# First layer's pre-mix normalisation: how the high parts of the scaled and shifted activations are produced, and the waits around them

A Trainium2 kernel in raw Bass, reviewed for correctness before it was run.

## The reference

~~~python
import jax, jax.numpy as jnp
from jax import lax
import numpy as np
D_MODEL = 1024
BATCH = 1
SEQ = 128
DEPTH = 2
DEC_BATCH = 1
DEC_SEQ = 256
PAST_LEN = 128
GRID_W = 64
N_HEADS = 8
QK_NOPE = 64
QK_ROPE = 32
QK_DIM = QK_NOPE + QK_ROPE
V_DIM = 64
Q_LORA = 384
KV_LORA = 256
ROPE_THETA = 10000.0
Q_BLOCK = 128
LRU_WIDTH = 1024
LRU_BLOCKS = 8
LRU_BW = LRU_WIDTH // LRU_BLOCKS
CONV_W = 4
LRU_C = 8.0
FF_HIDDEN = -(-8 * D_MODEL // (3 * 256)) * 256
N_MOD = 6
EPS = 1e-6
OFF_KV = Q_LORA
OFF_KR = OFF_KV + KV_LORA
OFF_LX = OFF_KR + QK_ROPE
OFF_LG = OFF_LX + LRU_WIDTH
OFF_MG = OFF_LG + LRU_WIDTH
IN_COLS = OFF_MG + 2 * D_MODEL
kernel_name = "hybrid_mla_rglru_diffusion_step"
def rms_norm(x, g):
    xf = x.astype(jnp.float32)
    y = xf * lax.rsqrt(jnp.mean(xf * xf, axis=-1, keepdims=True) + EPS)
    return (y * g.astype(jnp.float32)).astype(x.dtype)
def axial_rope_tables(n_tokens):
    rows = n_tokens // GRID_W
    row = jnp.repeat(jnp.arange(rows, dtype=jnp.float32), GRID_W)
    col = jnp.tile(jnp.arange(GRID_W, dtype=jnp.float32), rows)
    n_freq = QK_ROPE // 4
    inv = ROPE_THETA ** (-jnp.arange(n_freq, dtype=jnp.float32) / n_freq)
    ang = jnp.concatenate([row[:, None] * inv, col[:, None] * inv], axis=-1)
    return jnp.cos(ang), jnp.sin(ang)
def apply_rope(x, cos, sin):
    half = QK_ROPE // 2
    x1 = x[..., :half].astype(jnp.float32)
    x2 = x[..., half:].astype(jnp.float32)
    return jnp.concatenate([x1 * cos - x2 * sin, x1 * sin + x2 * cos], axis=-1).astype(x.dtype)
def attend(q, k, v):
    b, lq, h, dk = q.shape
    nb = lq // Q_BLOCK
    qb = jnp.swapaxes(q.reshape(b, nb, Q_BLOCK, h, dk), 0, 1)
    scale = dk ** -0.5
    def block(qi):
        s = jnp.einsum("bqhd,bkhd->bhqk", qi, k, preferred_element_type=jnp.float32) * scale
        p = jax.nn.softmax(s, axis=-1).astype(v.dtype)
        return jnp.einsum("bhqk,bkhd->bqhd", p, v)
    o = lax.map(block, qb)
    return jnp.swapaxes(o, 0, 1).reshape(b, lq, h * v.shape[-1])
def centred_conv(x, w, b):
    L = x.shape[1]
    xp = jnp.pad(x, ((0, 0), (CONV_W // 2, CONV_W - 1 - CONV_W // 2), (0, 0)))
    out = b
    for t in range(CONV_W):
        out = out + xp[:, t:t + L] * w[t]
    return out
def block_diag(x, w, b):
    bsz, L, _ = x.shape
    y = jnp.einsum("blnd,nde->blne", x.reshape(bsz, L, LRU_BLOCKS, LRU_BW), w)
    return y.reshape(bsz, L, LRU_WIDTH) + b
def rg_lru_direction(x, w_rg, b_rg, w_ig, b_ig, lam, h0, reverse):
    r = jax.nn.sigmoid(block_diag(x, w_rg, b_rg).astype(jnp.float32))
    i = jax.nn.sigmoid(block_diag(x, w_ig, b_ig).astype(jnp.float32))
    log_a = -LRU_C * jax.nn.softplus(-lam.astype(jnp.float32)) * r
    a = jnp.exp(log_a)
    u = jnp.sqrt(-jnp.expm1(2.0 * log_a)) * i * x.astype(jnp.float32)
    def step(h, au):
        a_t, u_t = au
        h = a_t * h + u_t
        return h, h
    h_last, hs = lax.scan(step, h0.astype(jnp.float32),
                          (jnp.swapaxes(a, 0, 1), jnp.swapaxes(u, 0, 1)), reverse=reverse)
    return jnp.swapaxes(hs, 0, 1), h_last
def mixer(h, p, latent, ckv_ctx, krope_ctx, hf0, hb0):
    b, L, _ = h.shape
    proj = h @ p["w_in"]
    q_lat = proj[..., :OFF_KV]
    kv_lat = proj[..., OFF_KV:OFF_KR]
    k_rope = proj[..., OFF_KR:OFF_LX]
    lru_x = proj[..., OFF_LX:OFF_LG]
    lru_gate = proj[..., OFF_LG:OFF_MG]
    merge = proj[..., OFF_MG:]
    q = (rms_norm(q_lat, p["g_q"]) @ p["w_q_up"]).reshape(b, L, N_HEADS, QK_DIM)
    q_nope, q_rope = q[..., :QK_NOPE], q[..., QK_NOPE:]
    ckv = rms_norm(kv_lat, p["g_kv"])
    if latent:
        cos, sin = axial_rope_tables(L)
        q_rope = apply_rope(q_rope, cos[:, None, :], sin[:, None, :])
        k_rope = apply_rope(k_rope, cos, sin)
        ckv_keys = jnp.concatenate([ckv, ckv_ctx.astype(ckv.dtype)], axis=1)
        krope_keys = jnp.concatenate([k_rope, krope_ctx.astype(k_rope.dtype)], axis=1)
    else:
        ckv_keys, krope_keys = ckv, k_rope
    lk = ckv_keys.shape[1]
    kv = (ckv_keys @ p["w_kv_up"]).reshape(b, lk, N_HEADS, QK_NOPE + V_DIM)
    k = jnp.concatenate([kv[..., :QK_NOPE],
                         jnp.broadcast_to(krope_keys[:, :, None, :], (b, lk, N_HEADS, QK_ROPE))], axis=-1)
    v = kv[..., QK_NOPE:]
    q = jnp.concatenate([q_nope, q_rope], axis=-1)
    y_mla = attend(q, k, v) @ p["w_o_mla"]
    xc = centred_conv(lru_x, p["conv_w"], p["conv_b"])
    hf_seq, hf = rg_lru_direction(xc, p["w_rg"][0], p["b_rg"][0], p["w_ig"][0], p["b_ig"][0],
                                  p["lru_lambda"][0], hf0, False)
    hb_seq, hb = rg_lru_direction(xc, p["w_rg"][1], p["b_rg"][1], p["w_ig"][1], p["b_ig"][1],
                                  p["lru_lambda"][1], hb0, True)
    y_lru = ((hf_seq + hb_seq).astype(h.dtype) * jax.nn.gelu(lru_gate)) @ p["w_o_lru"]
    gates = jax.nn.sigmoid(merge.astype(jnp.float32)).astype(h.dtype)
    y = (gates[..., :D_MODEL] * y_mla + gates[..., D_MODEL:] * y_lru) @ p["w_out"]
    return y, ckv, k_rope, hf, hb
def swiglu(h, p):
    gu = h @ p["w_ffn_in"]
    return (jax.nn.silu(gu[..., :FF_HIDDEN]) * gu[..., FF_HIDDEN:]) @ p["w_ffn_out"]
def layer(x, mod, p, latent, ckv_ctx, krope_ctx, hf0, hb0):
    sh1, sc1, g1, sh2, sc2, g2 = jnp.split(mod, N_MOD, axis=-1)
    h = rms_norm(x, p["g_pre_mix"]) * (1.0 + sc1) + sh1
    y, ckv, krope, hf, hb = mixer(h, p, latent, ckv_ctx, krope_ctx, hf0, hb0)
    x = x + g1 * rms_norm(y, p["g_post_mix"])
    h = rms_norm(x, p["g_pre_ffn"]) * (1.0 + sc2) + sh2
    x = x + g2 * rms_norm(swiglu(h, p), p["g_post_ffn"])
    return x, ckv, krope, hf, hb
def setup_inputs(seed: int = 0) -> dict:
    key = jax.random.key(seed)
    ks = jax.random.split(key, 40)
    def nrm(k, shape, scale):
        return jax.random.normal(k, shape, jnp.float32) * scale
    a0 = jax.random.uniform(ks[30], (DEPTH, 2, LRU_WIDTH), jnp.float32, 0.9, 0.999)
    s0 = a0 ** (1.0 / LRU_C)
    lam = jnp.log(s0) - jnp.log1p(-s0)
    return {
        "x_prompt": nrm(ks[0], (BATCH, SEQ, D_MODEL), 1.0),
        "x_sample": nrm(ks[1], (DEC_BATCH, DEC_SEQ, D_MODEL), 1.0),
        "cache_ckv": nrm(ks[2], (DEC_BATCH, DEPTH, PAST_LEN, KV_LORA), 1.0),
        "cache_krope": nrm(ks[3], (DEC_BATCH, DEPTH, PAST_LEN, QK_ROPE), 1.0),
        "state_lru_fwd": nrm(ks[4], (DEC_BATCH, DEPTH, LRU_WIDTH), 0.5),
        "state_lru_bwd": nrm(ks[5], (DEC_BATCH, DEPTH, LRU_WIDTH), 0.5),
        "c": nrm(ks[6], (DEC_BATCH, D_MODEL), 1.0),
        "c_ctx": nrm(ks[7], (D_MODEL,), 1.0),
        "w_mod": nrm(ks[8], (DEPTH, D_MODEL, N_MOD * D_MODEL), 0.5 * D_MODEL ** -0.5),
        "b_mod": nrm(ks[9], (DEPTH, N_MOD * D_MODEL), 0.1),
        "g_pre_mix": 1.0 + nrm(ks[10], (DEPTH, D_MODEL), 0.05),
        "g_post_mix": 1.0 + nrm(ks[11], (DEPTH, D_MODEL), 0.05),
        "g_pre_ffn": 1.0 + nrm(ks[12], (DEPTH, D_MODEL), 0.05),
        "g_post_ffn": 1.0 + nrm(ks[13], (DEPTH, D_MODEL), 0.05),
        "w_in": nrm(ks[14], (DEPTH, D_MODEL, IN_COLS), D_MODEL ** -0.5),
        "g_q": 1.0 + nrm(ks[15], (DEPTH, Q_LORA), 0.05),
        "w_q_up": nrm(ks[16], (DEPTH, Q_LORA, N_HEADS * QK_DIM), Q_LORA ** -0.5),
        "g_kv": 1.0 + nrm(ks[17], (DEPTH, KV_LORA), 0.05),
        "w_kv_up": nrm(ks[18], (DEPTH, KV_LORA, N_HEADS * (QK_NOPE + V_DIM)), KV_LORA ** -0.5),
        "w_o_mla": nrm(ks[19], (DEPTH, N_HEADS * V_DIM, D_MODEL), (N_HEADS * V_DIM) ** -0.5),
        "conv_w": nrm(ks[20], (DEPTH, CONV_W, LRU_WIDTH), CONV_W ** -0.5),
        "conv_b": nrm(ks[21], (DEPTH, LRU_WIDTH), 0.02),
        "w_rg": nrm(ks[22], (DEPTH, 2, LRU_BLOCKS, LRU_BW, LRU_BW), LRU_BW ** -0.5),
        "b_rg": nrm(ks[23], (DEPTH, 2, LRU_WIDTH), 0.1),
        "w_ig": nrm(ks[24], (DEPTH, 2, LRU_BLOCKS, LRU_BW, LRU_BW), LRU_BW ** -0.5),
        "b_ig": nrm(ks[25], (DEPTH, 2, LRU_WIDTH), 0.1),
        "lru_lambda": lam,
        "w_o_lru": nrm(ks[26], (DEPTH, LRU_WIDTH, D_MODEL), LRU_WIDTH ** -0.5),
        "w_out": nrm(ks[27], (DEPTH, D_MODEL, D_MODEL), D_MODEL ** -0.5),
        "w_ffn_in": nrm(ks[28], (DEPTH, D_MODEL, 2 * FF_HIDDEN), D_MODEL ** -0.5),
        "w_ffn_out": nrm(ks[29], (DEPTH, FF_HIDDEN, D_MODEL), FF_HIDDEN ** -0.5),
    }
def reference(x_prompt, x_sample, cache_ckv, cache_krope, state_lru_fwd, state_lru_bwd, c, c_ctx,
              w_mod, b_mod, g_pre_mix, g_post_mix, g_pre_ffn, g_post_ffn, w_in, g_q, w_q_up, g_kv,
              w_kv_up, w_o_mla, conv_w, conv_b, w_rg, b_rg, w_ig, b_ig, lru_lambda, w_o_lru, w_out,
              w_ffn_in, w_ffn_out):
    def params(l):
        return {"g_pre_mix": g_pre_mix[l], "g_post_mix": g_post_mix[l], "g_pre_ffn": g_pre_ffn[l],
                "g_post_ffn": g_post_ffn[l], "w_in": w_in[l], "g_q": g_q[l], "w_q_up": w_q_up[l],
                "g_kv": g_kv[l], "w_kv_up": w_kv_up[l], "w_o_mla": w_o_mla[l], "conv_w": conv_w[l],
                "conv_b": conv_b[l], "w_rg": w_rg[l], "b_rg": b_rg[l], "w_ig": w_ig[l], "b_ig": b_ig[l],
                "lru_lambda": lru_lambda[l], "w_o_lru": w_o_lru[l], "w_out": w_out[l],
                "w_ffn_in": w_ffn_in[l], "w_ffn_out": w_ffn_out[l]}
    x = x_prompt
    bp = x_prompt.shape[0]
    zeros_state = jnp.zeros((bp, LRU_WIDTH), jnp.float32)
    ckvs, kropes, hfs, hbs = [], [], [], []
    for l in range(DEPTH):
        mod_ctx = jax.nn.silu(c_ctx) @ w_mod[l] + b_mod[l]
        x, ckv, krope, hf, hb = layer(x, mod_ctx, params(l), False, None, None, zeros_state, zeros_state)
        ckvs.append(ckv)
        kropes.append(krope)
        hfs.append(hf)
        hbs.append(hb)
    y_prompt = x
    new_ckv = jnp.stack(ckvs, axis=1).astype(x_prompt.dtype)
    new_krope = jnp.stack(kropes, axis=1).astype(x_prompt.dtype)
    new_lru_fwd = jnp.stack(hfs, axis=1).astype(x_prompt.dtype)
    new_lru_bwd = jnp.stack(hbs, axis=1).astype(x_prompt.dtype)
    x = x_sample
    for l in range(DEPTH):
        mod_lat = (jax.nn.silu(c) @ w_mod[l] + b_mod[l])[:, None, :]
        x, _, _, _, _ = layer(x, mod_lat, params(l), True, cache_ckv[:, l], cache_krope[:, l],
                              state_lru_fwd[:, l], state_lru_bwd[:, l])
    y_sample = x
    return (y_prompt, y_sample, new_ckv, new_krope, new_lru_fwd, new_lru_bwd)
_drawn_inputs = setup_inputs
def setup_inputs(seed=0):
    import zlib
    import numpy as np
    out = dict(_drawn_inputs(seed))
    spreads = {}
    factors = {'cache_ckv': 4.0, 'cache_krope': 7.963, 'g_post_ffn': 2.8, 'g_q': 8.0, 'b_rg': 3.504}
    for name, (base, spread) in spreads.items():
        noise = np.random.default_rng([zlib.crc32(name.encode()), seed]).standard_normal(out[name].shape)
        drawn = base * np.exp(spread * noise) if base else spread * noise
        out[name] = __import__('jax').numpy.asarray(drawn.astype(out[name].dtype))
    for name, factor in factors.items():
        out[name] = (out[name] * factor).astype(out[name].dtype)
    return out
~~~

## The kernel before

This version passed the check below.

Parts that the change does not touch are left out, as marked.

~~~python
from contextlib import ExitStack
import numpy as np
import concourse.bass as bass
from concourse import mybir
P = 128
D = 1024
DEPTH = 2
PAST = 128
HEADS = 8
NOPE, ROPE, VD = 64, 32, 64
QK = NOPE + ROPE
QL, KVL = 384, 256
LRU = 1024
FF = 2816
NMOD = 6
GRID_W = 64
EPS = 1e-6
TP, TS = 128, 256
T = TP + TS
TK = T + PAST
C = D // P
FC = FF // P
QC, KC = QL // P, KVL // P
OFF_KV = QL
OFF_KR = OFF_KV + KVL
OFF_LX = OFF_KR + ROPE
OFF_LG = OFF_LX + LRU
OFF_MG = OFF_LG + LRU
SCALE = float(QK) ** -0.5
TINY = 1e-30
F = mybir.dt.float32
FR = mybir.dt.float32r
ALU = mybir.AluOpType
ACT = mybir.ActivationFunctionType
AX = mybir.AxisListType
EXP_LN = "natural_log_exp_and_others"
GROUPS = ((0, slice(0, TP)), (1, slice(TP, T)))
ROWS_A = {}
ROWS_B = {}
# ... lines 40 to 47 left out
NA = sum(k for _, k in ROWS_A.values())
NB = sum(k for _, k in ROWS_B.values())
MODS = ((6, "qk", "st_qkv"), (7, "gg1", "small"), (8, "m2a", "outs"), (9, "m1a", "outs"), (4, "m1b", None), (5, "ol1", None))
SUMMED = (10, 0, 2)
LATE = (6, 8)
EARLY = 4
SUM_AT = {(f"fi{1 + q * 5 // 4 // 4}", q * 5 // 4 % 4): ((EARLY, *SUMMED)[q // C], q % C) for q in range(4 * C)}
SUM_AT.update({("fo", 4 + q): (LATE[q // C], q % C) for q in range(2 * C)})
HOSTED = {host: r for r, host, _ in MODS}
PARTIAL = {r: i % 2 for i, (r, _, _) in enumerate(MODS)}
GAINS = {"mix": (4, 5), "ffn": (10, 11)}
TILES = (1, 2, 0)
NEXT = range(4)
FIRST = ((0, 2), (1, 3))
# ... lines 62 to 64 left out
def plan_loads():
    loads = []
    def mod(r, quarters):
        for i in quarters:
            loads.append(Load(("mod", r), 2, 512, False, [("rows", "w_mod", 2 * i, 2, r * 512, 512, 0)]))
# ... lines 70 to 118 left out
LOADS = plan_loads()
RAW = 3
SPL = 5
MODR = 2
SPLIT = [n for n, x in enumerate(LOADS) if x.split]
MODL = [n for n, x in enumerate(LOADS) if not x.split]
SIDX = {n: i for i, n in enumerate(SPLIT)}
MIDX = {n: i for i, n in enumerate(MODL)}
assert len(SPLIT) % RAW == 0 and len(SPLIT) % SPL == 0 and len(MODL) % MODR == 0, (len(LOADS), len(SPLIT))
def of_job(job):
    return [n for n, x in enumerate(LOADS) if x.job == job]
def pieces(load, dst, src):
    size = load.kc * load.cols
    if load.job[:2] not in ("qn", "kv"):
# ... lines 133 to 156 left out
def program(nc, A, plan):
    new_plan = {}
    with ExitStack() as ctx:
        def sb(name, shape, dt=F):
            return ctx.enter_context(nc.sbuf_tensor(name, shape, dt))
        def sem(name):
            return ctx.enter_context(nc.semaphore(name))
# ... lines 164 to 176 left out
        REGION = 2 * FC * T * 4
# ... lines 178 to 228 left out
        TB = T * 4
# ... lines 230 to 259 left out
        TURNED = slice(NOPE, QK)
# ... lines 261 to 263 left out
        ROWS = {which: [nc.alloc_sbuf_tensor_at(f"{name}_{which}", [P, 2, P], F, offset=at + 1024 * i)
                        for i, name in enumerate(("gain_bias", "gain_post", "gain_row"))]
                for which, at in (("mix", arena_at + keys_at), ("ffn", act_at))}
        GAIN = {"mix": gain_mix, "ffn": gain_ffn}
# ... lines 268 to 270 left out
        EARLY_ROWS = [region(f"early_{name}", 36 * TB + 8 * D + 1024 * i, [P, 2, P])
                      for i, name in enumerate(("gain_bias", "gain_post", "gain_row"))]
        late_sums = nc.alloc_sbuf_tensor_at("late_mod_sums", [P, 2, D], F, offset=act_at + 4096)
        gain_rows_out = nc.dram_tensor("gain_rows_out", [2 * DEPTH, 2, D], F, kind="Internal").ap()
# ... lines 275 to 280 left out
        ps = [ctx.enter_context(nc.psum_tensor(f"bank{i}", [P, 512], F)) for i in range(8)]
# ... lines 282 to 291 left out
        PE, AC, VE, GP = tensor_done, scalar_done, vector_done, gpsimd_done
# ... lines 293 to 367 left out
        def _(sp):
# ... lines 369 to 381 left out
            for l in range(DEPTH):
# ... lines 383 to 385 left out
                def vector_rows(l):
# ... lines 387 to 389 left out
                    for dst, rows in ((rows_a, ROWS_A), (rows_b, ROWS_B)):
                        for name, (r0, k) in rows.items():
# ... lines 392 to 396 left out
                            else:
                                src = src[l:l + 1, :].rearrange("a (n p) -> (a n) p", p=P)
                            sp.dma_start(dst[r0:r0 + k, :], src).then_inc(*rows_full.step(by=16))
                    rows_full.also("all", layer=l)
                def gain_inputs(which):
# ... lines 402 to 476 left out
                for n, load in enumerate(LOADS):
# ... lines 478 to 516 left out
                    for part in load.parts:
# ... lines 518 to 523 left out
                        else:
                            _, name, d, n0, o = part
                            dst = slot[:, o:o + 256].rearrange("p (n e) -> p n e", e=P)
                            src = A[name][l:l + 1, d, n0:n0 + 2, :, :]
                            sp.dma_start(dst, src.rearrange("a n k e -> k (a n) e")).then_inc(*full.step(by=16))
                    full.also("load", n)
            for a in TILES:
# ... lines 531 to 573 left out
        def _(pe):
# ... lines 575 to 591 left out
            for l in range(DEPTH):
# ... lines 593 to 595 left out
                def banks_free(job):
                    for (s, *label), prev in reads_before(job):
                        pe.wait_ge(*at(s, *label, prev=prev))
                def split_job(job, high, low, ready=None, ready_high=None, groups=None, after=None, between=None, bank_free=None):
                    if bank_free is None:
                        banks_free(job)
# ... lines 602 to 692 left out
                def gain_sums(which, job):
# ... lines 694 to 710 left out
                    ins.then_inc(*PE.step("gain_sums", which))
                def token_job(job, high, low, ready, after, begin_b, behind_first=None):
                    loads = of_job(job)
                    pairs = len(loads) // 2
# ... lines 715 to 758 left out
                def turn_first(lp, pre, job):
# ... lines 760 to 771 left out
                    for c in range(4):
                        if c < 2:
                            pe.wait_ge(*atp(VE, "sample", pre, c))
                        turned(atp, pre, job, c, (0,), "turned", layer=lp)
                    turn_next(lp, pre, job, 4)
                def turn_next(lp, pre, job, c):
                    atp = in_layer(lp)
                    pe.wait_ge(*atp(VE, "hfull", pre, c - (4 if c < 6 else 2)))
                    turned(atp, pre, job, c, TILES, "turned", layer=lp)
                def turn_between(lp, pre, job, places):
# ... lines 782 to 785 left out
                def first_product(half, i):
                    r = FIRST[half][i]
                    pe.wait_ge(start_mod[r], 16)
                    if half == 1:
                        pe.wait_ge(*at(AC, "moved", 2 + i))
                    o = ps[(2, 4)[half] + i]
                    for k in range(C):
# ... lines 793 to 814 left out
                if l == 0:
# ... lines 816 to 825 left out
                    def late_turned(c):
                        pe.wait_ge(*at(AC, "moved", (c - 4, c - 2)[c > 5]))
                        first_turned(at, c, range(3), "turned")
                    late_turned(4)
# ... lines 830 to 1047 left out
                def attention_steps(first):
# ... lines 1049 to 1057 left out
                    return between
                split_job("ol0", hh, hl, ready=(VE, "lru_low"), ready_high=(AC, "lru_high"), between=attention_steps(0))
                attention_step(12)
                split_job("ol1", hh, hl, between=attention_steps(13), bank_free=(VE, "mix_lru"))
                merged_first()
                split_job("om1", oh, ol)
                token_job("wo", hh, hl, "mix_low", {0: lambda: gain_sums("mix", "wo")} if l == 0 else {}, lambda: pe.wait_ge(*at(VE, "mix", 5)))
                turn_first(l, "ffn", "wo")
                for j in range(FC // 2):
                    split_job(f"fi{j}", hh, hl, ready=(VE, "h", "ffn") if j == 0 else None, ready_high=(AC, "hh", "ffn"),
                              between=turn_between(l, "ffn", "wo", {3: (5,), 11: (6,), 15: (7,)}) if j == 0 else None,
                              after={1: early_sums_out} if j == 5 and l + 1 < DEPTH else None)
                def output_sums():
                    gain_sums("ffn", "fo")
# ... lines 1072 to 1078 left out
        def _(ac):
# ... lines 1080 to 1086 left out
            for l in range(DEPTH):
# ... lines 1088 to 1090 left out
                def highs(job, i, ahead=0, layer=l):
                    upto = layer * len(SPLIT) + SIDX[of_job(job)[i]] + ahead
                    while made[0] <= upto:
# ... lines 1094 to 1098 left out
                        for high, w in pieces(LOADS[n], wh[m % SPL], raw[m % RAW]):
                            nc.scalar.activation(high, w, ACT.Copy).then_inc(*AC.step())
                        AC.also("high", n, layer=lm)
                        made[0] += 1
                def square(src, col, *label, layer=l):
                    if used[0] >= 3:
                        ac.wait_ge(AC.sem, used[1][-3])
                    nc.scalar.activation(squares_out[used[0] % 3], src, ACT.Square, accum_out=ss[:, col:col + 1]
                                         ).then_inc(*AC.step(*label, layer=layer))
                    used[0] += 1
                    used[1].append(AC.count)
                def sum_bias(col, bias):
                    ac.wait_ge(*last(l, AC))
                    nc.scalar.activation(ss[:, bias:bias + 1], ss[:, col:col + 1], ACT.Identity, scale=1.0 / D, bias=epsc[:, 0:1]
                                         ).then_inc(*AC.step())
                def root(col, bias, out, *label, layer=l):
                    ac.wait_ge(*last(l, AC))
                    nc.scalar.activation(ss[:, out:out + 1], ss[:, col:col + 1], ACT.Ln, scale=1.0 / D, bias=ss[:, bias:bias + 1]
                                         ).then_inc(*AC.step())
                    ac.wait_ge(*last(l, AC))
                    nc.scalar.activation(ss[:, out:out + 1], ss[:, out:out + 1], ACT.Exp, scale=-0.5).then_inc(*AC.step(*label, layer=layer))
                def y_square(job, post, a, h):
                    ac.wait_ge(*at(PE, job, a, h))
                    square(token_bank(job, a, h)[:, :], 2 * a + h, "ysq", post, a, h)
                    if h == 0:
                        sum_bias(2 * a, 12 + a)
                    else:
                        root(2 * a + 1, 12 + a, 18 + a, "y_root", post, a)
                def x_square(ready, pre, lp, a, h):
                    if ready is not None:
                        ac.wait_ge(*ready)
                    by_vector = a == 0 and ready is not None
                    square(x[:, a, 512 * h:512 * h + 512], 6 + 2 * a + h, *(("first_half", pre) if by_vector and h == 0 else ()), layer=lp)
                    if h == 0:
                        if not by_vector:
                            sum_bias(6 + 2 * a, 15 + a)
                    else:
                        if by_vector:
                            ac.wait_ge(*in_layer(lp)(VE, "first_half", pre))
                        root(7 + 2 * a, 15 + a, 21 + a, "x_root", pre, a, layer=lp)
                        if ready is None:
                            ac.wait_ge(*last(l, AC))
                            nc.scalar.activation(rstd[:, P * a:P * a + P], ident[:, :], ACT.Copy, scale=ss[:, 21 + a:22 + a]
                                                 ).then_inc(*AC.step("diag", a))
                def seam(job, post, pre, lp, next_job):
                    def y(a, h):
                        y_square(job, post, a, h)
                    def xs(a, h):
                        if pre is not None:
                            x_square(at(VE, "x", post, a, h), pre, lp, a, h)
                    for a, h in ((1, 0), (1, 1)):
                        y(a, h)
                    xs(1, 0)
                    xs(1, 1)
                    y(2, 0)
                    y(2, 1)
                    xs(2, 0)
                    y(0, 0)
                    xs(2, 1)
                    y(0, 1)
                    xs(0, 0)
                    xs(0, 1)
                    if pre is not None:
                        highs(next_job, 1, layer=lp)
                        act_highs(pre, lp, next_job, {1: 2, 4: 3})
                def act_highs(pre, lp, next_job, after):
                    atp = in_layer(lp)
                    for c in range(C):
                        ac.wait_ge(*atp(VE, "hfull", pre, c))
                        nc.scalar.activation(hh[:, c, :], t[c % 2][:, :], ACT.Copy).then_inc(*AC.step("hh", pre, c, layer=lp))
                        if c in after:
                            highs(next_job, after[c], layer=lp)
                def inverse_root(which, src, n, dst=rstd):
                    nc.scalar.activation(dst[:, :], src[:, 0:T], ACT.Ln, scale=1.0 / n, bias=epsc[:, 0:1]
                                         ).then_inc(*AC.step("rs", which))
                    ac.wait_ge(*last(l, AC))
                    nc.scalar.activation(dst[:, :], dst[:, :], ACT.Exp, scale=-0.5).then_inc(*AC.step("rstd", which))
                def make_high(dst, src, label, *out):
                    ac.wait_ge(*label)
                    nc.scalar.activation(dst, src, ACT.Copy).then_inc(*AC.step(*out))
                if l == 0:
                    nc.scalar.preload_act_table_set(EXP_LN)
                    ac.wait_ge(start_load, 16 * 3)
                    for a in range(3):
                        ac.wait_ge(start_x[min(a, 1)], 16)
                        for h in range(2):
                            x_square(None, "mix", 0, a, h)
                    for c in range(6):
                        if c == 5:
                            highs("lx0", 0)
                        ac.wait_ge(*at(PE, "turned", "mix", c))
                        nc.scalar.activation(qkv[:, c, :], turn_bank("fo", c)[:, 0:T], ACT.Copy).then_inc(*AC.step("moved", c))
                    act_highs("mix", 0, "lx0", {1: 1, 3: 2, 5: 3})
                ac.wait_ge(*at(VE, "abslam"))
                nc.scalar.activation(lam[0][:, :], lam[1][:, :], ACT.Exp, scale=-1.0).then_inc(*AC.step("explam"))
                highs("lx1", 0)
                ac.wait_ge(*at(VE, "onelam"))
                nc.scalar.activation(lam[1][:, :], lam[2][:, :], ACT.Ln).then_inc(*AC.step("lnlam"))
                highs("lx1", 3)
                def conv_centre(b):
                    for c in range(4 * b, 4 * b + 4):
                        ac.wait_ge(*at(PE, f"lx{b}", c % 4))
                        nc.scalar.activation(xc[:, c, :], bank(f"lx{b}", c % 4)[:, 0:T], ACT.Identity,
                                             scale=par_col("conv_w", 2 * C + c), bias=par_col("conv_b", c)
                                             ).then_inc(*AC.step("conv", c))
                conv_centre(0)
                highs("qk", 0)
                make_high(xch[:, 0, :], xc[:, 0, :], at(VE, "conv", 0), "xc_high", 0)
                highs("gates0", 0)
                make_high(xch[:, 1, :], xc[:, 1, :], at(VE, "conv", 1), "xc_high", 1)
                highs("qk", 1)
                conv_centre(1)
                highs("qk", 2)
                def gate_input_high(c):
                    ac.wait_ge(*at(PE, "gate", c - 2, 3))
                    make_high(xch[:, c % 2, :], xc[:, c, :], at(VE, "conv", c), "xc_high", c)
                def lru_gates(b, after):
                    for j in range(4):
                        c = 4 * b + j
                        if b == 1:
                            ac.wait_ge(*at(VE, "scan", c - 4))
                        for q in range(4):
                            ac.wait_ge(*at(PE, "gate", c, q))
                            dst = (r_ if q < 2 else i_)[:, q % 2, j, :]
                            nc.scalar.activation(dst, bank(f"gate{c}", q)[:, 0:T], ACT.Sigmoid,
                                                 bias=par_col("b_rg" if q < 2 else "b_ig", C * (q % 2) + c)
                                                 ).then_inc(*AC.step())
                        AC.also("gate", c)
                        ac.wait_ge(*last(l, AC))
                        for d in range(2):
                            nc.scalar.activation(tau[:, d, j, :], r_[:, d, j, :], ACT.Tanh,
                                                 scale=decay[:, C * d + c:C * d + c + 1]).then_inc(*AC.step())
                        AC.also("tau", c)
                        if c + 2 < (6, 8)[b]:
                            gate_input_high(c + 2)
                        highs(*after[j])
                def lru_coefficients(b, after):
                    nc.scalar.preload_act_table_set(EXP_LN)
                    ac.wait_ge(*last(l, AC))
                    order = [(j, d) for j in range(4) for d in range(2)]
                    for e in range(len(order) + 2):
                        if e < len(order):
# ... lines 1241 to 1243 left out
                            if e >= 2:
                                ac.wait_ge(*at(VE, "squared_root", c - 1, d))
                            nc.scalar.activation(t[e % 2][:, :], r_[:, d, j, :], ACT.Exp, scale=ndecay2[:, k:k + 1]).then_inc(*AC.step())
                            nc.scalar.activation(r_[:, d, j, :], r_[:, d, j, :], ACT.Exp, scale=ndecay[:, k:k + 1]
                                                 ).then_inc(*AC.step("a", c, d))
                        if e >= 2 and e % 2 == 0:
                            j = e // 2 - 1
                            c = 4 * b + j
                            ac.wait_ge(*at(VE, "squared_root", c, 1))
                            nc.scalar.activation(tau[:, :, j, :], tau[:, :, j, :], ACT.Ln, bias=epsc[:, 1:2]).then_inc(*AC.step())
                            ac.wait_ge(*last(l, AC))
                            nc.scalar.activation(tau[:, :, j, :], tau[:, :, j, :], ACT.Exp, scale=0.5).then_inc(*AC.step("root", c))
                        if e in after:
                            highs(*after[e])
                        if b == 0 and e in (2, 3):
                            latents(e + 2)
# ... lines 1260 to 1263 left out
                def latents(c):
                    job, b = ("qk", c) if c < 4 else ("kr", c - 4)
                    ac.wait_ge(*at(PE, job, b))
                    if c < 5:
                        nc.scalar.activation(latent_sq[c], bank(job, b)[:, 0:T], ACT.Square).then_inc(*AC.step("sqq", c))
                    nc.scalar.activation(qkv[:, c, :], bank(job, b)[:, 0:T], ACT.Copy).then_inc(*AC.step("qkv", c))
                lru_gates(0, (("gates0", 1), ("qk", 3), ("kr", 0), ("kr", 2)))
                for c in range(4):
# ... lines 1272 to 1274 left out
                for c in range(4):
                    ac.wait_ge(*at(PE, "gg0", c))
                    nc.scalar.activation(ybuf[:, c, :], bank("gg0", c)[:, 0:T], ACT.Copy).then_inc(*AC.step("gate_input", c))
                highs("gg1", 1)
                lru_gates(1, (("gates1", 1), ("gates1", 1), ("gg1", 3), ("m2a", 0)))
# ... lines 1280 to 1295 left out
                for k in range(QC):
                    make_high(qnh[:, k, :], qkv[:, k, :], at(VE, "qfull_c", k), "qn_high", k)
                highs("m1a", 1)
                for k in range(KC):
                    make_high(ch[:, k, 0:T], qkv[:, QC + k, :], at(VE, "ckv_full", k), "ckv_high", k)
                merge("m2b", m2, 4, "m2")
                highs("m1b", 0)
                ac.wait_ge(*at(PE, "cache"))
                for k in range(KC):
                    nc.scalar.activation(ch[:, k, T:TK], bank("small", 0)[:, k * P:k * P + P], ACT.Copy).then_inc(*AC.step())
                AC.also("cache_high")
                highs("m1b", 1)
                merge("m1a", m1, 0, "m1")
                highs("qn0", 0)
                ac.wait_ge(*at(PE, "outs"))
                nc.scalar.activation(out_c[:, :], bank("outs", 0)[:, 0:KVL], ACT.Copy).then_inc(*AC.step())
                nc.scalar.activation(out_k[:, :], bank("outs", 1)[:, P - ROPE:P], ACT.Copy).then_inc(*AC.step())
                nc.scalar.activation(out_h[:, :], bank("outs", 2)[0:2 * C, 0:P], ACT.Copy).then_inc(*AC.step("outs"))
                highs("qn1", 1)
                merge("m1b", m1, 4, "m1")
                def lru_highs(chunks):
                    for c in chunks:
                        make_high(hh[:, c, :], t[c % 2][:, :], at(VE, "lru_full", c), "lru_high", c)
                highs("kv", 0)
                lru_highs(range(0, 2))
                highs("kv", 1)
                ac.wait_ge(*at(VE, "ckv", KC - 1))
                for j in range(2):
                    for g in range(3):
                        ac.wait_ge(*at(PE, "qn", 3 * j + g))
                        if g < 2:
                            for e in range(2):
                                nc.scalar.activation(qt(4 * j + 2 * g + e)[0:NOPE, :], bank(f"qn{j}", g)[NOPE * e:NOPE * e + NOPE, 0:T],
                                                     ACT.Copy, scale=SCALE).then_inc(*AC.step())
                            AC.also("qn", 3 * j + g)
                        else:
# ... lines 1332 to 1345 left out
                for g in range(4):
                    ac.wait_ge(*at(PE, "vv", g))
                    nc.scalar.activation(vv[:, g, :], bank("vv", g)[:, :], ACT.Copy).then_inc(*AC.step("vv", g))
                highs("ol0", 1)
                def turned(s):
# ... lines 1351 to 1358 left out
                def out_high(g):
                    ac.wait_ge(*at(PE, "values", 6 * g + 5))
                    nc.scalar.activation(oh[:, g, :], bank("attn", 3)[:, 0:T], ACT.Copy).then_inc(*AC.step("o_high", g))
                for s in range(24):
                    n = TP if head_tile(s)[1] == 0 else TK - TP
# ... lines 1364 to 1405 left out
                if l + 1 < DEPTH:
                    highs("lx0", 0, layer=l + 1)
                    seam("fo", "ffn", "mix", l + 1, "lx0")
                else:
                    seam("fo", "ffn", None, None, None)
        @block.vector
        def _(ve):
# ... lines 1413 to 1416 left out
            for l in range(DEPTH):
# ... lines 1418 to 1462 left out
                def mod_partial(r):
                    if not runs(l, "mod", r):
                        VE.also("partial", r)
                        return
# ... lines 1467 to 1472 left out
                def mod_result(r):
                    if not runs(l, "mod", r):
                        VE.also("mod", r)
                        return
                    ve.wait_ge(*at(PE, "fold", r))
                    if r == 7:
                        ve.wait_ge(*at(AC, "cache_high"))
                    elif r in (8, 9):
                        ve.wait_ge(*at(AC, "outs"))
                    rows = mod[:, 4 * r:4 * r + 4, :]
                    for g, o in enumerate(fold_tiles(r)):
                        nc.vector.tensor_reduce(rows[:, g, :], o.rearrange("p (q m) -> p m q", q=4)[:, 0:2, :], AX.X, ALU.add
                                                ).then_inc(*VE.step())
                    own()
                    bias = par[:, 4 * r:4 * r + 4].rearrange("p (g a) -> p g a", a=1).to_broadcast([P, 4, 2])
                    nc.vector.tensor_tensor(rows, rows, bias, ALU.add).then_inc(*VE.step("mod", r))
                def next_rows_out():
                    ve.wait_ge(*at(PE, "next_sums"))
                    nc.vector.tensor_copy(next_rows[:, :], bank("fo_b", 3)[:, 0:P]).then_inc(*VE.step("next_rows"))
                def late_rows_out():
                    ve.wait_ge(*at(PE, "late_sums"))
                    nc.vector.tensor_copy(late_rows[:, :], bank("fo_b", 2)[:, T:512]).then_inc(*VE.step("late_rows"))
                def turned_mods(turned, r):
                    rows = turned.rearrange("p (b m) -> p b m", b=4)[:, :, 0:8].rearrange("p b (r g) -> p r b g", g=2)
                    bias = par[:, 4 * r:4 * r + 16].rearrange("p (r b a) -> p r b a", b=4, a=1).to_broadcast([P, 4, 4, 2])
                    nc.vector.tensor_tensor(mod[:, 4 * r:4 * r + 16, :].rearrange("p (r b) g -> p r b g", b=4), rows, bias, ALU.add
                                            ).then_inc(*VE.step())
                def next_mods():
                    ve.wait_ge(*at(PE, "next_turned"))
                    turned_mods(bank("fo_b", 3)[:, P:2 * P], 0)
                def late_mods():
                    ve.wait_ge(*at(PE, "late_turned"))
                    turned_mods(bank("fo_b", 3)[:, T:512], 6)
                def gain_rows(which, job):
                    bias, post, row = ROWS[which]
                    ve.wait_ge(*at(gain_full, "inputs", which))
                    ve.wait_ge(*at(PE, "gain_sums", which))
                    sums = bank(f"{job}_b", 2)[:, 0:2 * P].rearrange("p (h n) -> p h n", h=2)
                    nc.vector.tensor_tensor(row[:, :, :], sums, bias[:, :, :], ALU.add).then_inc(*VE.step())
                    own()
                    nc.vector.tensor_tensor(row[:, :, :], row[:, :, :], post[:, :, :], ALU.mult).then_inc(*VE.step("gain_rows", which))
                def early_rows():
                    bias, post, row = EARLY_ROWS
                    ve.wait_ge(*at(gain_full, "early_inputs"))
                    for i in range(2):
                        ve.wait_ge(*at(PE, "fi5", i))
                        nc.vector.tensor_tensor(row[:, i, :], bank("fi5", i)[:, T:512], bias[:, i, :], ALU.add).then_inc(*VE.step())
                    own()
                    nc.vector.tensor_tensor(row[:, :, :], row[:, :, :], post[:, :, :], ALU.mult).then_inc(*VE.step("early_rows"))
                def vec2(name):
                    return par_cols(name).rearrange("p (g a) -> p g a", a=1).to_broadcast([P, C, 2])
                def gain(dst, m, name, label, chunks=slice(0, C)):
                    own()
                    nc.vector.scalar_tensor_tensor(out=dst[:, chunks, :], in0=mod[:, m * C + chunks.start:m * C + chunks.stop, :], scalar=1.0,
                                                   in1=vec2(name)[:, chunks, :], op0=ALU.add, op1=ALU.mult).then_inc(*VE.step(*label))
                def shifted(pre, lp, job, dst_scale, shift, c, g):
                    toks = GROUPS[g][1]
                    src = qkv[:, c, :] if (pre, lp) == ("mix", 0) and c < 6 else turn_bank(job, c)
                    nc.vector.tensor_scalar(t[c % 2][:, toks], src[:, toks], dst_scale[:, c, g:g + 1],
                                            mod[:, shift * C + c, g:g + 1], ALU.mult, ALU.add).then_inc(*VE.step())
                def normalise(pre, lp, job, next_job, dst_scale, shift, after, chunks=range(C), early=()):
                    atp = in_layer(lp)
                    def low(c):
                        ve.wait_ge(*atp(AC, "hh", pre, c))
                        nc.vector.tensor_tensor(hl[:, c, :], t[c % 2][:, :], hh[:, c, :].bitcast(F), ALU.subtract
                                                ).then_inc(*VE.step("h", pre, c, layer=lp))
                    own()
                    for c in early:
                        ve.wait_ge(*atp(PE, "turn_sample", pre, c))
                        shifted(pre, lp, job, dst_scale, shift, c, 1)
                        VE.also("sample", pre, c, layer=lp)
                    if early:
                        scaled(pre, lp, 0)
                    for c in chunks:
                        ve.wait_ge(*(atp(AC, "moved", c) if (pre, lp) == ("mix", 0) and c < 6 else atp(PE, "turned", pre, c)))
                        if c >= 2:
                            own()
                        for g in range(2):
                            if g == 0 or c not in early:
                                shifted(pre, lp, job, dst_scale, shift, c, g)
                        VE.also("hfull", pre, c, layer=lp)
                        if c > chunks[0]:
                            low(c - 1)
                        if c in after:
                            lows(next_job, after[c], layer=lp)
                    low(chunks[-1])
                def scaled(pre, lp, a):
                    ve.wait_ge(*in_layer(lp)(AC, "x_root", pre, a))
                    own()
                    for h in range(2):
                        half = slice(512 * h, 512 * h + 512)
                        nc.vector.tensor_scalar(ytok[:, a, half], x[:, a, half], ss[:, 21 + a:22 + a], None, ALU.mult
                                                ).then_inc(*VE.step("scaled", pre, a, h, layer=lp))
                def residual(job, post, pre, lp):
                    gains = GAIN[post]
                    def y(a, h):
                        half = slice(512 * h, 512 * h + 512)
                        ve.wait_ge(*at(AC, "ysq", post, a, h))
                        nc.vector.tensor_tensor(ytok[:, a, half], token_bank(job, a, h)[:, :], gains[:, min(a, 1), half], ALU.mult
                                                ).then_inc(*VE.step("y", post, a, h))
                    def add(a, h):
                        half = slice(512 * h, 512 * h + 512)
                        ve.wait_ge(*at(AC, "y_root", post, a))
                        ve.wait_ge(*at(VE, "y", post, a, h))
                        nc.vector.scalar_tensor_tensor(out=x[:, a, half], in0=ytok[:, a, half], scalar=ss[:, 18 + a:19 + a], in1=x[:, a, half],
                                                       op0=ALU.mult, op1=ALU.add).then_inc(*VE.step("x", post, a, h))
                    own()
                    ve.wait_ge(*at(gain_full, "spread", post))
                    for a in TILES:
                        if a == 0 and pre is not None:
# ... lines 1583 to 1595 left out
                def first_mods(half):
# ... lines 1597 to 1600 left out
                    def added(i):
                        r = FIRST[half][i]
                        ve.wait_ge(*at(PE, "first_fold", r))
                        bias = par[:, 4 * r:4 * r + 4].rearrange("p (g a) -> p g a", a=1).to_broadcast([P, 4, 2])
                        o = ps[(1, 4)[half]][:, 8 * i:8 * i + 8].rearrange("p (g c) -> p g c", c=2)
                        nc.vector.tensor_tensor(mod[:, 4 * r:4 * r + 4, :], o, bias, ALU.add).then_inc(*VE.step())
                    copied(0)
                    if half == 0:
# ... lines 1609 to 1612 left out
                    if half == 1:
                        added(0)
                        lows("lx0", 2)
                    copied(1)
                    if half == 0:
                        lows("lx0", 0)
                    added(1)
                if l == 0:
                    for half in range(2):
                        chunks = slice(4 * half, 4 * half + 4)
                        first_mods(half)
                        gain(scale1, 1, "g_pre_mix", ("scale1", half), chunks)
                        normalise("mix", 0, "fo", "lx0", scale1, 0, ({2: 1}, {6: 3})[half], range(C)[chunks])
                own()
                nc.vector.tensor_scalar(lam[3][:, :], par_cols("lru_lambda"), -1.0, None, ALU.mult).then_inc(*VE.step())
# ... lines 1628 to 1657 left out
                def convolve(c):
                    for i, (tap, off) in enumerate(((0, -2), (1, -1), (3, 1))):
                        for g, toks in GROUPS:
                            a, b = toks.start, toks.stop
                            dst = slice(a - min(off, 0), b - max(off, 0))
                            frm = slice(dst.start + off, dst.stop + off)
# ... lines 1664 to 1667 left out
                def scans(c, j):
# ... lines 1669 to 1678 left out
                    for g, toks in GROUPS:
                        init = 0.0 if g == 0 else par_col("state_lru_bwd", c)
                        nc.vector.tensor_tensor_scan(tau[:, 1, j, toks][:, ::-1], r_[:, 1, j, toks][:, ::-1],
                                                     i_[:, 1, j, toks][:, ::-1], init, ALU.mult, ALU.add).then_inc(*VE.step())
                    own()
                    nc.vector.tensor_copy(hst[:, 0, c:c + 1], lruh[:, c, TP - 1:TP]).then_inc(*VE.step())
# ... lines 1685 to 1959 left out
_INS = ["x_prompt", "x_sample", "cache_ckv", "cache_krope", "state_lru_fwd", "state_lru_bwd", "c", "c_ctx", "w_mod", "b_mod",
        "g_pre_mix", "g_post_mix", "g_pre_ffn", "g_post_ffn", "w_in", "g_q", "w_q_up", "g_kv", "w_kv_up", "w_o_mla",
        "conv_w", "conv_b", "w_rg", "b_rg", "w_ig", "b_ig", "lru_lambda", "w_o_lru", "w_out", "w_ffn_in", "w_ffn_out"]
_OUTS = [("y_prompt", (1, TP, D)), ("y_sample", (1, TS, D)), ("new_ckv", (1, DEPTH, TP, KVL)),
         ("new_krope", (1, DEPTH, TP, ROPE)), ("new_lru_fwd", (1, DEPTH, LRU)), ("new_lru_bwd", (1, DEPTH, LRU))]
def constants():
# ... lines 1966 to 1970 left out
    ang = np.tile(ang.T, (2 * P // ROPE, 1))
# ... lines 1972 to 1977 left out
    return {"ident": np.eye(P, dtype=np.float32), "rot": np.kron(np.eye(k, dtype=np.float32), turn),
            "rep": np.tile(np.eye(ROPE, dtype=np.float32), (k, k)), "reprot": np.tile(turn, (k, k)),
            "fold": np.tile(np.eye(32, 2, dtype=np.float32), (P // 32, 1)), "cos": np.cos(ang).astype(np.float32), "sin": np.sin(ang).astype(np.float32)}
def tensors(nc, arrays):
    A = {n: nc.dram_tensor(f"in_{n}", a.shape, F, kind="ExternalInput").ap() for n, a in arrays.items()}
    A.update({n: nc.dram_tensor(f"out_{n}", shape, F, kind="ExternalOutput").ap() for n, shape in _OUTS})
# ... lines 1984 to 1996 left out
~~~

## The change

In layer 0 the Scalar engine builds the float32r high parts `hh` of chunks 0 and 4 itself, straight from the transposed copy it already holds in `qkv`, using `Identity` with `scale1` as scale and the shift row of `mod` as bias. It no longer waits for the Vector engine to write `t` and then copies it, so the first chunk of each half reaches the tensor engine sooner. The Vector engine still forms `t` and subtracts `hh` from it for the low part, and now waits on its own `hfull` label because the Scalar label no longer implies it. All other chunks, seams and layers keep the old path.

~~~diff
--- before.py
+++ after.py
@@ -1160,13 +1160,20 @@
                     xs(0, 1)
                     if pre is not None:
                         highs(next_job, 1, layer=lp)
                         act_highs(pre, lp, next_job, {1: 2, 4: 3})
-                def act_highs(pre, lp, next_job, after):
+                def high_of(src, dst_scale, shift, pre, lp, c, g):
+                    toks = GROUPS[g][1]
+                    nc.scalar.activation(hh[:, c, toks], src[:, toks], ACT.Identity, scale=dst_scale[:, c, g:g + 1],
+                                         bias=mod[:, shift * C + c, g:g + 1]).then_inc(*AC.step(*(("hh", pre, c) if g == 0 else ()), layer=lp))
+                def act_highs(pre, lp, next_job, after, made_of=()):
                     atp = in_layer(lp)
                     for c in range(C):
-                        ac.wait_ge(*atp(VE, "hfull", pre, c))
-                        nc.scalar.activation(hh[:, c, :], t[c % 2][:, :], ACT.Copy).then_inc(*AC.step("hh", pre, c, layer=lp))
+                        if c in made_of:
+                            made_of[c](c)
+                        else:
+                            ac.wait_ge(*atp(VE, "hfull", pre, c))
+                            nc.scalar.activation(hh[:, c, :], t[c % 2][:, :], ACT.Copy).then_inc(*AC.step("hh", pre, c, layer=lp))
                         if c in after:
                             highs(next_job, after[c], layer=lp)
                 def inverse_root(which, src, n, dst=rstd):
                     nc.scalar.activation(dst[:, :], src[:, 0:T], ACT.Ln, scale=1.0 / n, bias=epsc[:, 0:1]
@@ -1187,9 +1194,14 @@
                         if c == 5:
                             highs("lx0", 0)
                         ac.wait_ge(*at(PE, "turned", "mix", c))
                         nc.scalar.activation(qkv[:, c, :], turn_bank("fo", c)[:, 0:T], ACT.Copy).then_inc(*AC.step("moved", c))
-                    act_highs("mix", 0, "lx0", {1: 1, 3: 2, 5: 3})
+                    def moved_high(c):
+                        ac.wait_ge(*at(AC, "moved", c))
+                        ac.wait_ge(*at(VE, "scale1", c // 4))
+                        for g in (1, 0):
+                            high_of(qkv[:, c, :], scale1, 0, "mix", 0, c, g)
+                    act_highs("mix", 0, "lx0", {1: 1, 3: 2, 5: 3}, {0: moved_high, 4: moved_high})
                 ac.wait_ge(*at(VE, "abslam"))
                 nc.scalar.activation(lam[0][:, :], lam[1][:, :], ACT.Exp, scale=-1.0).then_inc(*AC.step("explam"))
                 highs("lx1", 0)
                 ac.wait_ge(*at(VE, "onelam"))
@@ -1533,8 +1545,9 @@
                 def normalise(pre, lp, job, next_job, dst_scale, shift, after, chunks=range(C), early=()):
                     atp = in_layer(lp)
                     def low(c):
                         ve.wait_ge(*atp(AC, "hh", pre, c))
+                        ve.wait_ge(*atp(VE, "hfull", pre, c))
                         nc.vector.tensor_tensor(hl[:, c, :], t[c % 2][:, :], hh[:, c, :].bitcast(F), ALU.subtract
                                                 ).then_inc(*VE.step("h", pre, c, layer=lp))
                     own()
                     for c in early:
~~~

## The check

The check is the build for the chip, then a run in the instruction-level simulator with its race detector on. The run must end, and the outputs must be finite and agree with the reference within bounds. The ways it can end:

A. it passes
B. a data race: two accesses to the same memory (SBUF, PSUM or DRAM) that nothing orders, a PSUM bank conflict among them
C. a semaphore race: a wait that different increments can meet, or an increment or clear that is not ordered with a wait and can change what the wait sees
D. deadlock or hang: instructions wait on each other for ever, whether the build finds the cycle, the simulator stops, or the run times out
E. NaN or inf turns up in an output or on the way
F. wrong values: finite, but they differ from the reference by more than the check allows
G. a read of memory that was never written or still holds another tile's data, or an access out of bounds
H. the build refuses the kernel: no space, an operand or instruction that the hardware rules do not allow, or a check of the builder such as low-precision accumulation
I. the chip stops the program with an error

## The review, before the run

**Inputs of the new activations.** `high_of` reads three things.
- `qkv[:, c, :]` was written by the Scalar engine itself. `ac.wait_ge(*at(AC, "moved", c))` covers this, and for both chunks the copy lies well back in its stream.
- `scale1[:, c, g:g+1]` is written by `gain(scale1, 1, "g_pre_mix", ("scale1", half), chunks)`. The wait is on `at(VE, "scale1", c // 4)`. Chunk 0 needs half 0 and chunk 4 needs half 1, which matches `chunks = slice(4 * half, 4 * half + 4)`.
- `mod[:, c, g:g+1]` has shift 0, so rows 0 and 4. `FIRST = ((0, 2), (1, 3))` puts r=0 (rows 0–3) in half 0 and r=1 (rows 4–7) in half 1. Both are added in `first_mods(half)`. `gain` then calls `own()` before it writes, so the `scale1` label implies that the `mod` rows have landed.

**Write of `hh` without `hfull`.** The lost wait is the main thing to examine. Between `scale1` and `hfull` for chunk 0 or 4, the Vector engine only passes `own()`, a wait on `moved`, and two `shifted` instructions. Those read `qkv`, `scale1` and `mod`, and they write `t[0]`. Any release of PSUM fold banks or start buffers that `hh` used to carry transitively is still carried by `scale1`, which follows `added` in Vector order.

**`t[0]` and the low part.** Formerly `hh` c implied `hfull` c, which ordered `low(c)` after the writes of `t`. That chain is gone for chunks 0 and 4, and `low` replaces it with `ve.wait_ge(*atp(VE, "hfull", pre, c))`. It is needed: the Trainium skill's VectorE page says program order alone does not make a same-engine read-after-write safe. The label is recorded in `normalise` before every call of `low(c)`, in every layer, so the self-wait cannot block. Reuse of `t[0]` by chunk 2 comes after `low(0)` and `own()`. Reuse by chunk 4 comes after `low(2)`, which waited for the Scalar read of chunk 2.

**Counts.** Each of the two chunks now takes two Scalar increments instead of one. The loop is `for g in (1, 0)` and the label goes to `g == 0`, so `hh` names the second instruction and covers both token ranges. Other labels come from recorded counts. An unlabelled `AC.step(layer=lp)` already occurs through `square`.

**Later overwrites.** `next_mods` and the next layer's `gain` rewrite `mod` rows 0–15 and `scale1`. The Vector engine has by then waited for `hh` 0 and 4 in `low`, so the Scalar reads are over. Half 1 writes rows and columns disjoint from those chunk 0 reads. `latents` overwrites `qkv` after the Scalar wait on `abslam`, which follows all the Vector `shifted` reads.

**Deadlock.** The Scalar wait moves to an earlier Vector event. Before half 1, Vector needs `hh` 3 and the highs for `lows("lx0", 2)`. Scalar issues both before chunk 4, since `highs` for index 2 follows c=3. No new cycle appears.

**Shapes and operands.** `GROUPS[g][1]` gives 128 or 256 columns on both sides. Scale and bias are `[P, 1]` float32, as in `conv_centre`, which already uses `Identity` with two pointer operands. `made_of=()` leaves the seam calls as they were.

**Numerics.** The skill's ScalarE page gives the affine step as one fused multiply-add, while Vector multiplies and then adds. The difference is at rounding level. `low` subtracts the actual `hh` from `t`, so `hh + hl` still reconstructs `t`, and the sample and prompt columns use their own `g`.

**Least trust.** The omitted allocations of `hh`, `scale1` and `mod` deserve the least trust, for an alias or a name local to another block. `mod` and `scale1` are used like the other shared tiles, and the unchanged ordering argument covers an alias of `hh`.

Chances: A 0.91, B 0.04, C 0.01, D 0.01, E 0.003, F 0.012, G 0.005, H 0.008, I 0.002.

Forecast: A

## The result

The version passed the check.

## An earlier try

An earlier version of this change failed with a data race:

~~~text
RaceCondition: Single-core race (core 0)
READ(t0) without proper synchronization with prior op WRITE(t0) which is DVE instruction #8, but this READ is only synchronized with DVE instructions through #7.
Prior Instruction I-12167 : DVE TensorScalarPtr wait:S[scalar_done]>=20 out=[dt.float32@t0_set:[[384, 128], [1, 128]]] in=[dt.float32@qkv_set:[[2304, 128], [1, 128]], dt.float32@scale1_set:[[16, 128], [1, 1]], dt.float32@mod_set:[[96, 128], [1, 1]]] op0=AluOpType.mult reverse0=False op1=AluOpType.add reverse1=False apply_transpose=False is_tensor_scalar_addr=False is_scalar_tensor_tensor=False is_tensor_tensor_scan=False negate_second_output=False  update:S[vector_done]++1
Current Instruction I-12173 : DVE TensorTensor wait:S[scalar_done]>=28 out=[dt.float32r@act_low_50_set:[[3072, 128], [1, 384]]] in=[dt.float32@t0_set:[[384, 128], [1, 384]], dt.float32@act_high_49_set:[[3072, 128], [1, 384]]] op=AluOpType.subtract  update:S[vector_done]++1
~~~

From that version to this one:

~~~diff
--- before.py
+++ after.py
@@ -1540,18 +1540,19 @@
                 def shifted(pre, lp, job, dst_scale, shift, c, g):
                     toks = GROUPS[g][1]
                     src = qkv[:, c, :] if (pre, lp) == ("mix", 0) and c < 6 else turn_bank(job, c)
                     nc.vector.tensor_scalar(t[c % 2][:, toks], src[:, toks], dst_scale[:, c, g:g + 1],
                                             mod[:, shift * C + c, g:g + 1], ALU.mult, ALU.add).then_inc(*VE.step())
                 def normalise(pre, lp, job, next_job, dst_scale, shift, after, chunks=range(C), early=()):
                     atp = in_layer(lp)
                     def low(c):
                         ve.wait_ge(*atp(AC, "hh", pre, c))
+                        ve.wait_ge(*atp(VE, "hfull", pre, c))
                         nc.vector.tensor_tensor(hl[:, c, :], t[c % 2][:, :], hh[:, c, :].bitcast(F), ALU.subtract
                                                 ).then_inc(*VE.step("h", pre, c, layer=lp))
                     own()
                     for c in early:
                         ve.wait_ge(*atp(PE, "turn_sample", pre, c))
                         shifted(pre, lp, job, dst_scale, shift, c, 1)
                         VE.also("sample", pre, c, layer=lp)
                     if early:
                         scaled(pre, lp, 0)
~~~

## Which parts matter

Each of these was run through the same check:

- the change without its part at lines 1191 to 1191 (from `act_highs("mix", 0, "lx0", {1: 1, 3: 2, 5: 3})`) of the kernel before: passed the check
- the change without its part at lines 1537 to 1537 (from `nc.vector.tensor_tensor(hl[:, c, :], t[c % 2][:, :], hh[:, c, :].bitca`) of the kernel before: failed with a data race ("RaceCondition: Single-core race (core 0) / READ(t0) without proper synchronization with prior op WRITE(t0) which is DVE instruction #8, but this READ is only synchronized with DVE instructions through #7. / Prior Instruction I-12167 : DVE TensorScalarPtr wait:S[scalar_done]>=20 out=[dt.float32@t0_set:[[384, 128], [1, 128]]] in=[dt.float32@qkv_set:[[2304, 128], [1, 128]], dt.float32@scale1_set:[[16, 128], [1, 1]], dt.float32@mod_set:[[96, 128], [1, 1]]] op0=AluOpType.mult reverse0=False op1=AluOpType.add reverse1=False apply_transpose=False is_tensor_scal")

## Why

The risky place is the low part. Before the change, `low(c)` needed only one wait, `ve.wait_ge(*atp(AC, "hh", pre, c))`. The Scalar instruction behind that label first waited on `hfull` and then read `t[c % 2]`. So `hh` c implied that both Vector writes of `t` had finished.

For chunks 0 and 4 of layer 0's pre-mix normalisation, `high_of` now builds `hh` from `qkv`, `scale1` and `mod` and never touches `t`. The label `hh` then says nothing about `t`. The added line `ve.wait_ge(*atp(VE, "hfull", pre, c))` restores the order.

The runs decide this. The earlier try, without that line, stopped with a race on `t0`. Its prior instruction is the 128-column `shifted` write and its current one is the subtract of `low`. Taking that part out of the final version gives the same race.

The race is at chunk 0. Before the first write of chunk 2 there are at least eight Vector increments: two from `added` (the call for r=0 must lie in the lines left out), one from `gain`, four from `shifted` and one from `low(0)`. Write #8 therefore comes before chunk 2, and among the earlier chunks only chunk 0 writes `t[0]`.

The code shows why chunk 0 is exposed. `low(0)` runs after the writes of chunk 1, and `if c >= 2:` skips `own()` at chunks 0 and 1. The message fits that: the read is synchronised only through #7, just before the first `t0` write.

At chunk 5 `own()` is called before `low(4)`. Its body is left out. If it waits for the latest Vector count, as its uses suggest, chunk 4 was already covered. A version with the wait for chunk 0 alone was not run.

Leaving out the call `act_highs("mix", 0, "lx0", ..., {0: moved_high, 4: moved_high})` and keeping the old one passed. So the added wait does no harm where `hh` still comes from `t`. The label is recorded by `VE.also("hfull", pre, c, layer=lp)` before each `low(c)`, so Vector never waits for its own later work.

The inputs of `high_of` are ordered as follows.
- `qkv` is the Scalar engine's own earlier output, guarded by `ac.wait_ge(*at(AC, "moved", c))`. This exists only for chunks below 6; 0 and 4 qualify.
- `scale1` is guarded by `ac.wait_ge(*at(VE, "scale1", c // 4))`, half 0 for chunk 0 and half 1 for chunk 4. Waiting on half 0 for chunk 4 would read columns whose write is not ordered (not run).
- `mod` rows 0 and 4 come from r=0 and r=1 in `FIRST = ((0, 2), (1, 3))`. Both are added before `gain`, whose `own()` precedes the `scale1` label.

The `hh` label sits on the second of the two activations: the loop is `for g in (1, 0)` and the label goes to `g == 0`. With the loop order reversed, the label would cover only the prompt columns while `low` reads all 384 (not run).

The numbers hold because `low` subtracts the `hh` that was actually written from `t`. A small difference between the two engines' affine steps goes into `hl`. No run shown measures that difference, and none shows whether the change saves time.

## On a chip

The simulator pass gives neither the chip's timing nor the rounding of the `Identity` activation there. The Trainium skill's page "VectorE: DVE Perf Modes" reports stale reads measured on trn2 between consecutive Vector instructions without a semaphore, and that AWS's compiler treats a same-engine read-after-write as needing one, which supports keeping the `hfull` wait on hardware. The page also says that one intervening Vector instruction removed the staleness in its cases. Here the two `shifted` writes of chunk 1 stand between, so those measurements do not show this read going stale. That `hl` absorbs a small difference between the two affine results rests on the code; no chip run is shown.

## The review in hindsight

The deciding step was right: "Formerly `hh` c implied `hfull` c, which ordered `low(c)` after the writes of `t`. That chain is gone for chunks 0 and 4, and `low` replaces it with `ve.wait_ge(*atp(VE, "hfull", pre, c))`." The earlier try and the run without that line both fail with exactly the race this step predicts.

One point could have been sharper. The review treats chunks 0 and 4 alike. The condition `if c >= 2:` puts an `own()` at chunk 5, ahead of `low(4)`, while no `own()` stands between the writes of chunk 0 and `low(0)`. Reading that condition would have located the exposed place at chunk 0, where the race message puts it. The forecast did not depend on it.

The closing remark gives the least trust to allocations left out. The runs show that the place that mattered was the shown wait in `low`.

## What to carry to other kernels

When a producer is changed to compute a value from other sources, list every ordering its old wait carried to third parties. Here a Scalar label had also been ordering Vector's read of its own `t`, and with the new source that order had to be stated by an explicit wait.

Treat a read on the same engine as needing a wait on the write, and look for loop trips in which the usual self-wait is skipped, such as the first two here.
